# A change to a kernel

A Trainium2 kernel in Tile. Each change is traced through the code before it is run; then its result is given, and at the end why.

## The inputs

From the reference program:

~~~python
D_MODEL = 1024
BATCH = 1
SEQ = 512
DEPTH = 2
DEC_BATCH = 8
DEC_SEQ = 4
PAST_LEN = 4096
PAGE_SIZE = 128
N_AB = (DEPTH + 1) // 2
N_SSD = DEPTH // 2
ML_HEADS = 4
ML_DK = D_MODEL // 16
ML_DV = D_MODEL // 8
ML_QK = ML_HEADS * ML_DK
ML_V = ML_HEADS * ML_DV
GLA_HEADS = 4
GLA_DK = D_MODEL // 16
GLA_DV = D_MODEL // 8
GLA_QK = GLA_HEADS * GLA_DK
GLA_V = GLA_HEADS * GLA_DV
GLA_RANK = 16
GLA_TAU = 16.0
MIX_WIDTH = ML_V + GLA_V
AB_SPLITS = (ML_QK, ML_QK, ML_V, ML_V, ML_HEADS, ML_HEADS,
             GLA_QK, GLA_QK, GLA_V, GLA_V, GLA_RANK)
AB_IN = 2 * ML_QK + 2 * ML_V + 2 * ML_HEADS + 2 * GLA_QK + 2 * GLA_V + GLA_RANK
SSD_INNER = 2 * D_MODEL
SSD_HEADDIM = 64
SSD_HEADS = SSD_INNER // SSD_HEADDIM
SSD_STATE = 128
SSD_GROUPS = 4
SSD_HPG = SSD_HEADS // SSD_GROUPS
SSD_CONV = 4
SSD_CONV_DIM = SSD_INNER + 2 * SSD_GROUPS * SSD_STATE
SSD_IN = SSD_INNER + SSD_CONV_DIM + SSD_HEADS
D_FF = 4 * D_MODEL
CHUNK = 64
DN_ALPHA = (2 * DEPTH) ** 0.25
~~~

The reference program's inputs, by name, type and shape:

~~~text
x_prompt: float32 [1, 512, 1024]
x_sample: float32 [8, 4, 1024]
state_mlstm_C: float32 [1, 8, 4, 64, 128]
state_mlstm_n: float32 [1, 8, 4, 64]
state_mlstm_m: float32 [1, 8, 4]
state_gla_S: float32 [1, 8, 4, 64, 128]
state_ssd_h: float32 [1, 8, 32, 64, 128]
state_ssd_conv: float32 [1, 8, 3, 3072]
ab_w_in: float32 [1, 1024, 3096]
ab_ig_bias: float32 [1, 4]
ab_fg_bias: float32 [1, 4]
ab_ml_norm: float32 [1, 512]
ab_gla_wa2: float32 [1, 16, 256]
ab_gla_ba: float32 [1, 256]
ab_gla_norm: float32 [1, 512]
ab_w_out: float32 [1, 1024, 1024]
ssd_w_in: float32 [1, 1024, 5152]
ssd_conv_w: float32 [1, 4, 3072]
ssd_conv_b: float32 [1, 3072]
ssd_dt_bias: float32 [1, 32]
ssd_a_log: float32 [1, 32]
ssd_d: float32 [1, 32]
ssd_norm: float32 [1, 2048]
ssd_w_out: float32 [1, 2048, 1024]
mlp_w1: float32 [2, 1024, 4096]
mlp_w2: float32 [2, 4096, 1024]
ln_mix_g: float32 [2, 1024]
ln_mix_b: float32 [2, 1024]
ln_mlp_g: float32 [2, 1024]
ln_mlp_b: float32 [2, 1024]
~~~

## The kernel

This version passes the check below. Parts that the changes do not touch are left out, as marked.

~~~python
from contextlib import ExitStack, nullcontext
import numpy as np
import concourse.bass as bass
import concourse.tile as tile
from concourse import mybir
from concourse._compat import with_exitstack
F32 = mybir.dt.float32
F32R = mybir.dt.float32r
U32 = mybir.dt.uint32
AF = mybir.ActivationFunctionType
ALU = mybir.AluOpType
AX = mybir.AxisListType
PSUM = bass.MemoryType.PSUM
P = 128
D = 1024
KT = 8
NP = 512
NB, LS = 8, 4
NS = NB * LS
T = NP + NS
TH = T // 2
PB = NP - TH
HALVES = ((0, TH), (TH, T))
ALPHA = 4.0 ** 0.25
EPS = 1e-5
BIG = 1e38
# ... lines 27 to 33 stand in the diff
    i = np.arange(P)
    c["ident"] = np.eye(P)
    for L in LEVELS:
        s, t = i[:, None], i[None, :]
        m = (s // (2 * L) == t // (2 * L)) & (s % (2 * L) < L) & (t % (2 * L) >= L)
        c[f"lv{L}"] = m[:, i % (2 * L) >= L]
    c["hm"] = np.stack([i < 64, i >= 64], 1)
    hs = np.zeros((P, 2, P))
    for h in range(4):
        hs[h, h // 2, (h % 2) * 64:(h % 2) * 64 + 64] = 1
    c["hfeat"] = hs
# ... lines 45 to 61 left out
    off, cols = {}, []
    n = 0
    for k, v in c.items():
        v = np.asarray(v, np.float32).reshape(P, -1)
        off[k] = (n, v.shape[1])
        n += v.shape[1]
        cols.append(v)
    return off, np.ascontiguousarray(np.concatenate(cols, 1)), sel.astype(np.float32)
COFF, CONSTS, SEL = _consts()
def _sconsts():
    i = np.arange(P)
# ... lines 73 to 79 stand in the diff
        n += v.shape[1]
        cols.append(np.asarray(v, np.float32))
    return off, np.ascontiguousarray(np.concatenate(cols, 1)), np.repeat(r[None], 32, 0).astype(np.float32)
SOFF, SCONSTS, SRMASK = _sconsts()
class WeightStream:
    def __init__(self, tc, raw, hl, bufs):
        self.tc, self.nc, self.raw, self.hl, self.bufs = tc, tc.nc, raw, hl, bufs
        self.blocks, self.tiles, self.done, self.used = [], [], 0, 0
        self.extra, self.extra_phase, self.extra_bufs, self.turn = None, None, 0, 0
    def plan(self, phase, src):
        self.blocks.append((phase, src))
    def lend(self, pool, phase, bufs):
        self.extra, self.extra_phase, self.extra_bufs = pool, phase, bufs
    def _emit(self):
# ... lines 94 to 102 left out
        with self.tc.high_priority():
# ... lines 104 to 106 left out
            lo = pool.tile([P, kt, P], F32R, tag="wlo", name="wlo")
# ... lines 108 to 110 left out
    def ahead(self, n):
        while self.done < n:
            self._emit()
    def next(self):
        look = self.bufs + (self.extra_bufs if self.extra_phase is not None else 0)
        while self.done < len(self.blocks) and len(self.tiles) < self.used + look:
# ... lines 117 to 122 left out
def trunk_kernel(ctx, tc, a, stages=("ab", "mlp0", "ssd", "mlp1")):
    nc = tc.nc
    V, S, G, TE = nc.vector, nc.scalar, nc.gpsimd, nc.tensor
    cst = ctx.enter_context(tc.tile_pool(name="cst", bufs=1))
# ... lines 127 to 135 stand in the diff
    for st in stages:
        if st == "ab":
            for w in [a["ab_gate"]] + [a["ab_in"][b] for b in range(24)]:
                ws.plan("ab", w)
            for b in range(8):
                ws.plan("abo", a["ab_out"][b])
        elif st == "ssd":
            for w in [a["ssd_dt"]] + [a["ssd_in"][b] for b in range(40)]:
                ws.plan("ssd", w)
# ... lines 145 to 161 left out
    def split(hi, lo, src):
        S.copy(hi, src)
        V.tensor_tensor(lo, src, hi.bitcast(F32), ALU.subtract)
    def take_x(pool, bufs=12):
        for h in range(2):
            ws.ahead(h + 1)
            with tc.high_priority():
                for k in range(0, KT, 2):
                    t = pool.tile([P, 2, TH], F32, tag="ft", name="xin", bufs=bufs)
                    nc.sync.dma_start(out=t, in_=a["xT"][h, :, k:k + 2])
                    split(xh[h][:, k:k + 2], xl[h][:, k:k + 2], t)
        ws.ahead(3)
        nc.sync.dma_start(out=lnp, in_=a["lnp"])
    def new_xf(pool, src):
        for h in range(2):
            xf[h] = pool.tile([P, KT, TH], F32, name=f"xf{h}", bufs=1)
# ... lines 178 to 184 stand in the diff
        q[0][0] = next(q[0][1], None)
        if q[0][0] is None:
            q.pop(0)
    def tick():
        for q in lanes.values():
            if q and q[0][0] > 0:
                q[0][0] -= 1
            elif q:
                advance(q)
    def flush():
        while any(lanes.values()):
            for q in lanes.values():
                if q:
# ... lines 198 to 205 stand in the diff
        for k in range(k0, k0 + kt):
            rh, rl = rhs(k, hf)
            for wt, rt in ((hi, rh), (hi, rl), (lo, rh)):
                tick()
                last[0] = TE.matmul(ps[:, :TH], wt[:, k, :], rt, start=i == 0, stop=i == n - 1).ins
                i += 1
        if evac is not None:
            with tc.high_priority():
                evac(hf, ps[:, :TH])
    def xrhs(k, hf):
        return xh[hf][:, k, :], xl[hf][:, k, :]
    def phase(ntile, rhs, kt, evac, head=0, tail=0, after=None):
        def group(ms):
            wt = [ws.next() for _ in ms]
            for hf in range(2):
                for m, w in zip(ms, wt):
                    dense(w, rhs, kt, hf, lambda h, p, m=m: evac(m, h, p))
                if after is not None and ms[-1] == ntile - 1:
                    after(hf)
# ... lines 225 to 266 left out
        S.activation(rs, rs, AF.Exp, scale=-0.5)
# ... lines 268 to 280 left out
    def mlp(l, pool, xp, out):
        for c in range(4):
            hid = {}
            def ev1(m, hf, ps):
# ... lines 285 to 287 left out
                c0, c1 = HALVES[hf]
# ... lines 289 to 292 left out
            def hrhs(k, hf):
                c0, c1 = HALVES[hf]
# ... lines 295 to 301 left out
    def ab(pool):
        take_x(pool)
        con = pool.tile([P, CONSTS.shape[1]], F32, name="con", bufs=1)
        nc.sync.dma_start(out=con, in_=a["consts"])
        def C(k, pat=None, **kw):
            o, n = COFF[k]
            v = con[:, o:o + n]
            return v.rearrange(pat, **kw) if pat else v
        ident = C("ident")
        hm = C("hm")
        hfeat = C("hfeat", "p (q c) -> p q c", q=2)
        hstk, i4, hmask, seqm = C("hstk"), C("i4"), C("hmask"), C("seqm")
        selr = pool.tile([P, 4, P], F32R, name="selr", bufs=1)
        selt = pool.tile([P, 4, P], F32, tag="sc", name="selt", bufs=4)
        nc.sync.dma_start(out=selt, in_=a["sel"])
        S.copy(selr, selt)
        prm = pool.tile([P, 13], F32, name="prm", bufs=1)
# ... lines 319 to 330 left out
        def sc(name, shape=(P, NP)):
            return pool.tile(list(shape), F32, tag="sc", name=name, bufs=4)
        def small(name, shape, tag=None, bufs=1):
            return pool.tile(list(shape), F32, tag=tag or name, name=name, bufs=bufs)
        def rows_bc(r):
            S.copy(rb[0:4], r)
            V.tensor_tensor(rb[32:36], r, rb[0:4].bitcast(F32), ALU.subtract)
        def row_bc(h):
            p = pm("rowbc")
            for j in range(2):
# ... lines 341 to 350 stand in the diff
        def tokmajor(key, h):
            x = fm[key + "v", h]
            if h == 0:
                vt[key] = pool.tile([P, 4, 4, 130], F32, tag="vt", name="vt", bufs=2)
                G.memset(vt[key][:, :, :, 128:], 1.0)
                vraw[key] = pool.tile([P, 4, NS], F32, tag="vs", name="vs", bufs=1)
            yield W["v"]
            p = pm("vtr")
            for b in range(4):
                TE.transpose(p[:, b * P:(b + 1) * P], x[:, b * P:(b + 1) * P], ident)
            S.copy(vt[key][:, :, h, :128], p.rearrange("p (b c) -> p b c", b=4))
# ... lines 362 to 371 left out
        def evac(m, hf, ps):
            key = order[m]
            c0, c1 = HALVES[hf]
# ... lines 375 to 396 left out
            if hf == 1:
                ready.add(key)
        order = [("gate", 0)] + [(k, i) for k, n in (("gq", 2), ("gk", 2), ("gv", 4), ("mq", 2), ("mk", 2),
                                                     ("mv", 4), ("gg", 4), ("mo", 4)) for i in range(n)]
        def head_out(mx, key, h, sT, enm=None):
            pp = [pm("num"), pm("num")]
            w = 128 if enm is None else 130
            num = [pp[i // 2][:, 130 * (i % 2):130 * (i % 2) + w] for i in range(4)]
            st = small("bst", [P, 4, 6], bufs=2)
            mv = small("bmv", [P, 4, 2], bufs=2)
            for i in range(4):
# ... lines 408 to 413 stand in the diff
            f = small("hf", [P, 4], bufs=2)
            nb = small("hb", [P, 4], bufs=2)
            if enm is None:
                S.activation(f, var, AF.Ln, bias=epsc)
                S.activation(f, f, AF.Exp, scale=-0.5)
# ... lines 419 to 431 left out
            hn = sc("hn")
# ... lines 433 to 442 left out
        def finish(mx, kk, hf):
            c0, c1 = HALVES[hf]
# ... lines 445 to 466 left out
        def sample(key, q_, ksT, kstk, w, wl0, cols, den):
# ... lines 468 to 477 left out
            c0 = []
# ... lines 479 to 505 left out
            for q in range(2):
                G.tensor_tensor(c0[q], c0[q], wl0[:, q, :, None].broadcast_to([P, NB, 128]), ALU.mult)
                nn = small("nn", [P, NB])
                for b0, b1 in ((0, 3), (3, 6), (6, 8)):
                    nb = b1 - b0
# ... lines 511 to 530 left out
            sq = small("ssq", [P, P])
# ... lines 532 to 551 left out
        def gla_decay():
            gla["A"] = []
            for q in range(2):
                A = ft("A")
                t = ft("lat")
                for hf in range(2):
                    c0, c1 = HALVES[hf]
# ... lines 559 to 568 left out
        def gla_scores():
# ... lines 570 to 573 left out
            A, Q, K = gla["A"], [fm["gq", i] for i in range(2)], [fm["gk", i] for i in range(2)]
# ... lines 575 to 583 left out
            for q in range(2):
# ... lines 585 to 589 left out
                for e in range(2):
# ... lines 591 to 594 left out
                    V.tensor_tensor(sT[:, e, 0:4], p.rearrange("p (b c) -> p b c", b=4),
                                    ident[:, None, :].broadcast_to([P, 4, P]), ALU.mult)
                for L in LEVELS[::-1] + (128, 256):
                    z = zk[n % 2]
                    n += 1
                    nb = NP // (2 * L)
# ... lines 601 to 607 stand in the diff
                    m = max(L, 64)
                    zq = pool.tile([P, 256 // m, 2, m], F32, tag="zq", name="zq", bufs=2)
                    for e in range(2):
# ... lines 611 to 615 left out
                    yield W["lev"]
                    if L <= 128:
# ... lines 618 to 621 left out
                        pv = p.rearrange("p (b e t) -> p e b t", e=2, t=m)
# ... lines 623 to 636 left out
                kd = sc("kd")
# ... lines 638 to 646 left out
            for L, mk in ((0, "seye"), (1, "sl1"), (2, "sl2")):
                z = skz[L % 2]
                zq = small("szq", [P, 2, NS])
                for q in range(2):
                    As, Qs, Ks = A[q][:, NP:], Q[q][:, NP:], K[q][:, NP:]
                    if L:
                        F = small("sF", [P, NS])
# ... lines 654 to 676 left out
            V.tensor_scalar(t, gla["A"][q][:, NP - 1:NP], 1.0 / 16, None, ALU.mult)
# ... lines 678 to 688 left out
        def gla_samples():
            A, K = gla["A"], [fm["gk", i] for i in range(2)]
# ... lines 691 to 711 left out
        ml = {}
# ... lines 713 to 760 left out
            cols = pool.tile([P, 4, 68], F32, name="cols", bufs=1)
# ... lines 762 to 780 left out
        def ml_head(h):
# ... lines 782 to 785 left out
                ml["E"] = pool.tile([P, 2, 10, P], F32, tag="sT", name="E", bufs=2)
# ... lines 787 to 796 left out
            K, Q = fm["mk", q], fm["mq", q]
# ... lines 798 to 826 left out
        def ml_samples():
            sv = ml["sv"]
            K, Q = [fm["mk", i] for i in range(2)], [fm["mq", i] for i in range(2)]
# ... lines 830 to 838 left out
            E = small("sE", [P, NS])
            V.tensor_scalar(E, sv[:, 32:64], sv[:, 0:1], 0.0, ALU.add, ALU.min)
            S.activation(E, E, AF.Exp)
            V.tensor_tensor(E, E, C("smask"), ALU.mult)
# ... lines 843 to 878 left out
        heads = [ws.next() for _ in range(HEAD)]
# ... lines 880 to 890 left out
        for hf in range(2):
            for m, w in enumerate(tails, len(order) - 4):
                dense(w, xrhs, KT, hf, lambda h, p, m=m: evac(m, h, p))
            if hf == 0:
                flush()
            finish(gla, 4, hf)
            finish(ml, 0, hf)
    def ssd_consts(pool):
        con = pool.tile([P, SCONSTS.shape[1]], F32, name="scon", bufs=1)
        nc.sync.dma_start(out=con, in_=a["sconsts"])
        prm = pool.tile([P, 24 * 5 + 16 + 16 + 2], F32, name="sprm", bufs=1)
        nc.sync.dma_start(out=prm, in_=a["ssd_prm"])
# ... lines 903 to 922 stand in the diff
        dtb, al = prm[:32, 152:153], prm[:32, 153:154]
        ncp = pool.tile([P, 24, 3], F32, name="ncp", bufs=1)
# ... lines 925 to 932 stand in the diff
        sb = {}
        TQ = T // 4
        def ev_dt(hf, ps):
# ... lines 936 to 939 left out
            for q in range(2):
                r = slice(64 * hf + 32 * q, 64 * hf + 32 * q + 32)
                x = ps[:32, q * TQ:(q + 1) * TQ]
                V.tensor_scalar(sb["v"][r], x, dtb, 0.0, ALU.add, ALU.max)
                S.activation(sb["e"][r], x, AF.Abs, bias=dtb)
        def dt_rows():
            v, e, s_, p_ = (sb[n] for n in "vesp")
# ... lines 947 to 961 left out
            S.activation(nA, al, AF.Exp)
            s_, v = rows[96:128], dw
# ... lines 964 to 968 left out
            S.activation(s_, cs, AF.Exp)
            nc.sync.dma_start(out=d_ecs, in_=s_)
            dl = pool.tile([32, 12], F32, name="dl", bufs=1)
# ... lines 972 to 978 stand in the diff
                                c3[:, :, l - 1:l].broadcast_to([32, n, l]), c3, ALU.subtract)
# ... lines 980 to 991 stand in the diff
                if hf == 0:
                    ci = st["ci"] = cpool.tile([P, NC], F32, tag="ci", name="ci", bufs=2)
                    G.memset(ci[:, 0:3], 0.0)
                    G.tensor_copy(ci[:, NX:].rearrange("p (b t) -> p b t", t=7)[:, :, 0:3], cv0[:, m])
                    S.copy(ci[:, 3:3 + TH], ps)
                    return
                ci = st["ci"]
                S.copy(ci[:, 3 + TH:NX], ps[:, :PB])
                cis = ci[:, NX:].rearrange("p (b t) -> p b t", t=7)
                S.copy(cis[:, :, 3:7], ps[:, PB:].rearrange("p (b t) -> p b t", t=LS))
            def post():
# ... lines 1003 to 1008 left out
                S.activation(acc[:, :n], ci[:, :n], AF.Identity, scale=cw[:, m, 0:1], bias=cw[:, m, 4:5])
                for w in range(1, 4):
                    V.scalar_tensor_tensor(acc[:, :n], ci[:, w:w + n], cw[:, m, w:w + 1], acc[:, :n], ALU.mult, ALU.add)
                v4 = acc[:, NX:].rearrange("p (b t) -> p b t", t=7)[:, :, :LS]
                o4 = out[:, NP:].rearrange("p (b t) -> p b t", t=LS)
# ... lines 1014 to 1016 left out
                V.scalar_tensor_tensor(o4, o4, 1.0, v4, ALU.add, ALU.mult)
            return ev, post
        Y, sqs, tanh = [None] * 4, {}, [None]
# ... lines 1020 to 1025 stand in the diff
                TE.transpose(p[:, b * P:(b + 1) * P], Bf[:, b * P:(b + 1) * P], ident)
            S.copy(Bt[:, 0:4], p.rearrange("p (b c) -> p b c", b=4))
# ... lines 1028 to 1119 stand in the diff
                th = ypool.tile([P, TH], F32, tag="zt", name="zt", bufs=3)
                with tc.issue_after(tanh[0]) if g == 3 else nullcontext():
                    t = S.activation(th, ps, AF.Tanh, scale=0.5).ins
                if g == 2 or (j, hf) == (3, 1):
                    tanh[0] = t
                V.scalar_tensor_tensor(th, th, 1.0, ps, ALU.add, ALU.mult)
                y = Y[g][:, j, c0:c1]
                G.tensor_tensor(y, y, th, ALU.mult)
            return ev
        def squares(g):
            for hf, (c0, c1) in enumerate(HALVES):
                sq = sqs[g, hf] = ypool.tile([P, TH], F32, name=f"sq{g}{hf}", bufs=1)
# ... lines 1132 to 1136 left out
        def norms(gs):
            ps = {}
# ... lines 1139 to 1147 left out
        def parts(g, hi, lo):
            for hf, (c0, c1) in enumerate(HALVES):
                for j in range(4):
                    y, w = Y[g][:, j, c0:c1], ng[:, 4 * g + j:4 * g + j + 1]
                    h = hi(j, hf) if callable(hi) else hi[:, j, c0:c1]
                    if lo is None or callable(hi):
                        S.activation(h, y, AF.Identity, scale=w)
                    if lo is not None:
                        l = lo(j, hf) if callable(lo) else lo[:, j, c0:c1]
                        V.scalar_tensor_tensor(l, y, w, h.bitcast(F32), ALU.mult, ALU.subtract)
        def one(ev):
# ... lines 1159 to 1165 stand in the diff
            evs = [ev_conv(m, out) for m, out in ((16 + g, Bf), (20 + g, Cf)) + tuple((4 * g + j, Y[g][:, j]) for j in range(4))]
            if g == 0:
                evs = [(ev_dt, dt_rows)] + evs
                wt = ahead or [(ws.next(), None) for _ in range(HEAD)]
                for hf in range(2):
                    for (w, ps), (ev, post) in zip(wt, evs):
                        if hf == 0 and ps is not None:
                            with tc.high_priority():
                                ev(hf, ps[:, :TH])
                        else:
                            dense(w, xrhs, KT, hf, ev)
                        if hf == 1:
                            post()
                evs = evs[HEAD:]
            for ev, post in evs:
# ... lines 1181 to 1200 stand in the diff
                        dense(w, xrhs, KT, hf, ev_z(g, j))
            squares(g)
            if g == 2:
                norms((0, 1))
            if g == 0:
                parts(0, yh[0], None)
        return Y, yh, sqs, parts, norms
    def ssd_out(Y, yh, sqs, parts, norms, pool, xp, ypool):
# ... lines 1209 to 1211 left out
        yh.append(pool.tile([P, 4, T], F32R, name="yh1", bufs=1))
        parts(1, yh[1], None)
        lows.append(ypool.tile([P, 4, T], F32R, tag="Y", name="yl1", bufs=4))
        parts(1, yh[1], lows[1])
        def add(g):
            res = residual(g == 0)
            def ev(m, hf, ps):
                t = pool.tile([P, TH], F32, tag="ot", name="ot", bufs=2)
                V.tensor_tensor(t, ps, sqs[g, hf], ALU.mult)
                res(m, hf, t)
            return ev
        def rhs(k, hf):
            s_ = slice(*HALVES[hf])
# ... lines 1225 to 1241 left out
    spill, ahead = a["xT"], None
    left = ctx.enter_context(ExitStack())
    while n < len(stages):
        st = stages[n]
        src = spill
        with ExitStack() as stk:
            if st == "ssd":
                right = stk.enter_context(ExitStack())
                ypool = right.enter_context(tc.tile_pool(name="ssdy", bufs=1, side="right", reuse_waits="tile"))
                dram = right.enter_context(tc.tile_pool(name="ssdd", bufs=1, space=bass.MemoryType.DRAM))
                if n == 0:
                    consts = ssd_consts(left.enter_context(tc.tile_pool(name="ssdc", bufs=1, reuse_waits="tile")))
                with tc.tile_pool(name="ssd", bufs=1, reuse_waits="tile") as pool:
# ... lines 1255 to 1261 stand in the diff
                        tc.manual_schedule(engines={mybir.EngineType.PE}):
                    ab(pool)
                if "ssd" in stages:
                    consts = ssd_consts(left.enter_context(tc.tile_pool(name="ssdc", bufs=1, reuse_waits="tile")))
            xp = stk.enter_context(tc.tile_pool(name=f"x{n}", bufs=1, side="right" if st == "ab" else "left", reuse_waits="tile"))
# ... lines 1267 to 1273 stand in the diff
                    phase(8, xrhs, KT, residual(True, xp), tail=TAIL, after=lambda hf: launch(layernorm(hf, 0, xp)))
                n += 1
            elif st == "ssd":
                with tc.tile_pool(name="ssdo", bufs=1, reuse_waits="tile") as pool, \
                        tc.tile_pool(name="hlxs", bufs=2, reuse_waits="tile") as hlx:
                    ws.lend(hlx, "ssdo", 2)
                    ssd_out(*out, pool, xp, ypool)
                right.close()
                n += 1
            if n < len(stages) and stages[n].startswith("mlp"):
                with tc.tile_pool(name=stages[n], bufs=1, reuse_waits="tile") as pool, \
                        tc.tile_pool(name="hlxm" + stages[n], bufs=HLX, reuse_waits="tile") as hlx:
                    ws.lend(hlx, stages[n], HLX)
                    mlp(int(stages[n][3]), pool, xp, a["yT"] if n + 1 == len(stages) else None)
                    if n + 1 < len(stages):
                        ws.lend(None, None, 0)
                        ahead = [(ws.next(), psd.tile([P, 512], F32, tag="d", name="psd") if m < 3 else pm("psd"))
                                 for m in range(HEAD)]
                        for w, ps in ahead:
                            dense(w, xrhs, KT, 0, None, ps=ps)
# ... lines 1294 to 1300 stand in the diff
                for h in range(2):
                    nc.gpsimd.dma_start(out=spill[h], in_=xf[h])
            elif not stages[-1].startswith("mlp"):
                flush()
                for h in range(2):
                    nc.sync.dma_start(out=a["yT"][h], in_=xf[h])
def _blocks(w, cols):
    k, n = w.shape
    return w.reshape(k // P, P, n // cols, cols).transpose(2, 1, 0, 3)
def _cols(v):
    return v.reshape(-1, P).T
def layout(i):
# ... lines 1313 to 1320 left out
    sp = dict(mq=(0, 256), mk=(256, 512), mv=(512, 1024), mo=(1024, 1536), mi=(1536, 1540), mf=(1540, 1544),
# ... lines 1322 to 1329 left out
    prm = np.zeros((P, 13), w.dtype)
# ... lines 1331 to 1353 left out
    o["ssd_out"] = np.concatenate([_blocks(w[:D], P), _blocks(w[D:], P)], 0)
    prm = np.zeros((P, 154), w.dtype)
    prm[:, :120] = np.concatenate([i["ssd_conv_w"][0], i["ssd_conv_b"]], 0).reshape(5, 24, P).transpose(2, 1, 0).reshape(P, 120)
    prm[:, 120:136] = _cols(i["ssd_norm"][0])
    prm[:, 136:152] = _cols(np.repeat(i["ssd_d"][0], 64))
# ... lines 1359 to 1369 stand in the diff
    st = lambda v: v.transpose(2, 1, 0, 3).reshape(1, NB, 4, 64, P)
    return dict(y_prompt=y[:NP].reshape(1, NP, D), y_sample=y[NP:].reshape(NB, LS, D),
                p_C=r["p_C"].transpose(1, 0, 2).reshape(1, 1, 4, 64, P), p_n=r["p_n"].T.reshape(1, 1, 4, 64),
                p_m=r["p_m"].reshape(1, 1, 4), p_S=r["p_S"].transpose(1, 0, 2).reshape(1, 1, 4, 64, P),
# ... lines 1374 to 1380 stand in the diff
          "s_C", "s_n", "s_m", "s_S", "s_h", "s_conv")
def kernel(**inputs):
    import concourse.bacc as _bacc
    from concourse.bass_utils import run_bass_kernel_spmd as _run
    nc = _bacc.Bacc("TRN2", target_bir_lowering=False, num_devices=1)
    arrays = layout({k: np.asarray(v) for k, v in inputs.items()})
# ... lines 1387 to 1393 left out
    return tuple(np.ascontiguousarray(out[k]) for k in _ORDER)
~~~

## The check

Each version is built for the chip and then run in the instruction-level simulator with its race detector on. The run must end, and the outputs must be finite and agree with the reference within bounds. A version can fail by a data race, a semaphore race, a deadlock, NaN or inf, wrong values, a read of memory that it has not written, or a refusal by the build. The simulator fills memory that was never written with NaN and refuses most reads of bytes that still belong to an earlier tile. Tile gives a tile its slot at its first write; tiles of one tag take their slots in the order in which the code first writes them, while other ready work may be reordered; a deadlock over slots is found when the kernel is built.

## Change 1, to the kernel above

~~~diff
--- before.py
+++ after.py
@@ -27,7 +27,7 @@
 HLB, HLX = 5, 4
 HEAD, TAIL = 5, 5
 LNW = 8, 24, 50
-W = dict(dec=12, gates=60, sc=12, lev=16, v=8, kd=8, out=20, end=12, c0=20, u=10, s=12, ml=14)
+W = dict(dec=12, gates=240, sc=12, lev=10, v=8, kd=8, out=20, end=12, c0=20, u=10, s=12, ml=12, dt=200, sg=30, sx=11, sq=4)
 LEVELS = (64, 32, 16, 8, 4, 2, 1)
 def _consts():
     c = {}
@@ -73,7 +73,7 @@
     s, t = np.arange(P)[:, None] % 32, np.arange(32)[None]
     r = np.ones(T); r[:NP:P] = 0; r[NP::LS] = 0
     c = dict(ident=np.eye(P), causal=i[:, None] <= i[None], smask=(s // LS == t // LS) & (s <= t),
-             seqm=s // LS == np.arange(NB)[None])
+             seqm=s // LS == np.arange(NB)[None], seye=s == t)
     off, cols, n = {}, [], 0
     for k, v in c.items():
         off[k] = (n, v.shape[1])
@@ -127,9 +127,12 @@
     raw = ctx.enter_context(tc.tile_pool(name="raw", bufs=3))
     hl = ctx.enter_context(tc.tile_pool(name="hl", bufs=HLB))
     psd = ctx.enter_context(tc.tile_pool(name="psd", bufs=3, space=PSUM))
-    psm = ctx.enter_context(tc.tile_pool(name="psm", bufs=5, space=PSUM))
+    psm = ctx.enter_context(tc.tile_pool(name="psm", bufs=1, space=PSUM))
     def pm(name):
-        return psm.tile([P, 512], F32, tag="m", name=name)
+        turn[0] += 1
+        k = spare[0] and turn[0] % 5 == 0
+        return psm.tile([P, 512], F32, tag="k" if k else "m", name=name, bufs=1 if k else 4)
+    turn, spare = [0], [True]
     S.preload_act_table_set("natural_log_exp_and_others")
     dpool = ctx.enter_context(tc.tile_pool(name="dpool", bufs=1, space=bass.MemoryType.DRAM))
     ws = WeightStream(tc, raw, hl, HLB)
@@ -178,7 +181,10 @@
             if src is not None:
                 S.dma_start(out=xf[h], in_=src[h])
     lanes, last = {}, [None]
-    turn, wide = [0], [False]
+    ready = set()
+    def need(*keys):
+        while not ready.issuperset(keys):
+            yield 0
     def launch(gen, lane="norm"):
         lanes.setdefault(lane, []).append([next(gen), gen])
     def advance(q):
@@ -198,8 +204,7 @@
                     advance(q)
     def dense(w, rhs, kt, hf, evac, k0=0, ps=None):
         if ps is None:
-            turn[0] += 1
-            ps = pm("psd") if wide[0] and turn[0] % 2 else psd.tile([P, 512], F32, tag="d", name="psd")
+            ps = psd.tile([P, 512], F32, tag="d", name="psd")
         n = kt * 3
         i = 0
         hi, lo = w
@@ -341,10 +346,6 @@
                 TE.matmul(p[:, 256 * j:256 * j + 256], selr[:, h], rb[:, 256 * j:256 * j + 256], start=True, stop=True)
             return p
         gate = ft("gate")
-        ready = set()
-        def need(*keys):
-            while not ready.issuperset(keys):
-                yield 0
         fm = {}
         vt = {}
         vraw = {}
@@ -408,6 +409,7 @@
                 for j in range(i + 1):
                     TE.matmul(num[i], sT[:, i] if j == i else sT[:, (4, 7, 9)[j] + i - j - 1], vt[key][:, j, h, :w],
                               start=j == 0, stop=j == i)
+            for i in range(4):
                 V.bn_stats(st[:, i], num[i][:, :128])
                 V.bn_aggr(mv[:, i], st[:, i])
             mean, var = mv[:, :, 0], mv[:, :, 1]
@@ -601,7 +603,7 @@
                     Av = A[q][:, :NP].rearrange("p (n u l) -> p n u l", u=2, l=L)
                     F = sc("F")
                     Fv = F.rearrange("p (n u l) -> p n u l", u=2, l=L)
-                    V.tensor_tensor(F.rearrange("p (n c) -> p n c", n=nb), A[q][:, :NP].rearrange("p (n c) -> p n c", n=nb),
+                    G.tensor_tensor(F.rearrange("p (n c) -> p n c", n=nb), A[q][:, :NP].rearrange("p (n c) -> p n c", n=nb),
                                     Av[:, :, 0, L - 1:L].broadcast_to([P, nb, 2 * L]), ALU.subtract)
                     S.activation(Fv[:, :, 1], Fv[:, :, 1], AF.Exp, scale=1.0 / 16)
                     S.activation(Fv[:, :, 0], Fv[:, :, 0], AF.Exp, scale=-1.0 / 16)
@@ -903,20 +905,17 @@
         V.tensor_scalar(prm[:, :136], prm[:, :136], 0.5, None, ALU.mult)
         cv0 = pool.tile([P, 24, NB, 3], F32, name="cv0", bufs=1)
         nc.sync.dma_start(out=cv0, in_=a["conv0"])
-        xz = []
-        for i in range(2):
-            t = pool.tile([P, 8, P], F32, name=f"xz{i}", bufs=1)
-            G.memset(t, 0.0)
-            xz.append(t)
-        return con, prm, cv0, xz
+        Cm = pool.tile([P, NB * 68], F32R, name="Cm", bufs=1)
+        G.memset(Cm.bitcast(F32), 0.0)
+        return con, prm, cv0, Cm
     def ssd(pool, ypool, dram, right, ahead, consts):
         conv = ExitStack()
         cpool = conv.enter_context(tc.tile_pool(name="conv", bufs=1, side="right", reuse_waits="tile"))
-        con, prm, cv0, xz = consts
+        con, prm, cv0, Cm = consts
         def C(k):
             o, n = SOFF[k]
             return con[:, o:o + n]
-        ident, causal, smask, seqm = C("ident"), C("causal"), C("smask"), C("seqm")
+        ident, causal, smask, seqm, seye = C("ident"), C("causal"), C("smask"), C("seqm"), C("seye")
         cw = prm[:, :120].rearrange("p (m w) -> p m w", w=5)
         ng, dsk = ypool.tile([P, 16], F32, name="ng", bufs=1), prm[:, 136:152]
         V.tensor_copy(ng, prm[:, 120:136])
@@ -925,8 +924,11 @@
         NX = 3 + NP
         NC = NX + 7 * NB
         rows = pool.tile([P, T], F32, tag="E", name="rows", bufs=2)
-        cols = pool.tile([P, 5, 96], F32, name="scols", bufs=1)
-        dec = pool.tile([P, 32, 12], F32, name="dec", bufs=1)
+        cols = pool.tile([P, 5, 64], F32, name="scols", bufs=1)
+        ncs = pool.tile([P, 5, 32], F32, name="ncs", bufs=1)
+        ecs = pool.tile([64, 32], F32, name="ecs", bufs=1)
+        dec = pool.tile([P, 32, 4], F32, name="dec", bufs=1)
+        decs = pool.tile([P, 16, NB], F32, name="decs", bufs=1)
         d_cs = dram.tile([32, T], F32, name="d_cs")
         d_ecs = dram.tile([32, T], F32, name="d_ecs")
         d_dec = dram.tile([32, 12], F32, name="d_dec")
@@ -972,7 +974,9 @@
             V.tensor_copy(dl[:, 0:4], s_[:, 127:NP:P])
             V.tensor_copy(dl[:, 4:12], s_[:, NP + LS - 1::LS])
             nc.sync.dma_start(out=d_dec, in_=dl)
-            S.dma_start(out=dec, in_=d_dec[None].broadcast_to([P, 32, 12]))
+            S.dma_start(out=dec, in_=d_dec[None, :, 0:4].broadcast_to([P, 32, 4]))
+            for e in range(2):
+                S.dma_start(out=decs[64 * e:64 * e + 64], in_=d_dec[None, e::2, 4:].broadcast_to([64, 16, NB]))
             for o, n, l in ((0, 4, P), (NP, NB, LS)):
                 c3 = cs[:, o:o + n * l].rearrange("p (n l) -> p n l", l=l)
                 V.tensor_tensor(v[:, o:o + n * l].rearrange("p (n l) -> p n l", l=l),
@@ -980,12 +984,18 @@
             S.activation(v, v, AF.Exp)
             V.tensor_tensor(dw, v, dt, ALU.mult)
         def dt_cols():
+            yield W["dt"]
             p1, p2 = pm("rt"), pm("rt2")
             for b in range(4):
                 TE.transpose(p1[:, b * 96:(b + 1) * 96], rows[:96, b * P:(b + 1) * P], ident[:96, :96])
             TE.transpose(p2[:NS, :96], rows[:96, NP:], ident[:96, :96])
-            V.tensor_copy(cols[:, 0:4], p1[:, :384].rearrange("p (b c) -> p b c", b=4))
-            V.tensor_copy(cols[:NS, 4], p2[:NS, :96])
+            for o, b, q in ((slice(0, P), slice(0, 4), p1[:, :384].rearrange("p (b c) -> p b c", b=4)),
+                            (slice(0, NS), slice(4, 5), p2[:NS, None, :96])):
+                V.tensor_copy(cols[o, b], q[:, :, 32:])
+                V.tensor_scalar(ncs[o, b], q[:, :, :32], -1.0, None, ALU.mult)
+            for e in range(2):
+                S.activation(ecs[NS * e:NS * e + NS], ncs[:NS, 4], AF.Exp, scale=-1.0)
+            ready.add("dt")
         def ev_conv(m, out):
             st = {}
             def ev(hf, ps):
@@ -1020,6 +1030,8 @@
         def group(g, Bf, Cf):
             X = Y[g]
             heads = slice(8 * g, 8 * g + 8)
+            yield W["sg"]
+            yield from need("dt")
             Bt = pool.tile([P, 5, P], F32, tag="Bt", name="Bt", bufs=1)
             p = pm("Btp")
             for b in range(4):
@@ -1028,92 +1040,130 @@
             p = pm("Bts")
             TE.transpose(p[:NS, :P], Bf[:, NP:], ident)
             S.copy(Bt[:NS, 4], p[:NS, :P])
-            hT = None
-            xts = {}
-            for b in range(5):
+            states, tls = [None], {}
+            def scores(b):
                 n = P if b < 4 else NS
                 tk = slice(b * P, b * P + n)
                 E = pool.tile([P, 8, P], F32, tag="E", name="E", bufs=2)
                 E = E[:n, :, :n]
                 S.dma_start(out=E, in_=d_cs[heads, tk][None].broadcast_to([n, 8, n]))
-                ec = pool.tile([P, 4, P], F32, tag="ec", name="ec", bufs=2)
-                if b > 0:
+                ec = None
+                if b in (1, 2, 3):
+                    ec = pool.tile([P, 4, P], F32, tag="ec", name="ec", bufs=2)
                     for e in range(2):
-                        S.dma_start(out=ec[64 * e:64 * e + 64, :, :n],
-                                    in_=d_ecs[8 * g + e:8 * g + 8:2, tk][None].broadcast_to([64, 4, n]))
+                        S.dma_start(out=ec[64 * e:64 * e + 64], in_=d_ecs[8 * g + e:8 * g + 8:2, tk][None].broadcast_to([64, 4, n]))
                 p = pm("xt")
                 for j in range(4):
                     TE.transpose(p[:n, j * P:(j + 1) * P], X[:, j, tk], ident)
-                pv = p[:n].rearrange("p (j e c) -> p j e c", j=4, e=2)
-                z = xz[b % 2]
-                dtc = cols[:n, b, 32 + 8 * g:40 + 8 * g].rearrange("p (j e) -> p j e", e=2)
-                for e in range(2):
-                    V.tensor_tensor(z[:n, e::2, 64 * e:64 * e + 64], pv[:, :, e], dtc[:, :, e, None].broadcast_to([n, 4, 64]), ALU.mult)
+                c = pm("cb")
+                TE.matmul(c[:n, :n], Bf[:, tk], Cf[:, tk], start=True, stop=True)
+                z = pool.tile([P, 512], F32, tag="z", name="z", bufs=2)
                 xw = pool.tile([P, 512], F32, tag="xw", name="xw", bufs=2)
-                V.tensor_tensor(xw[:n].rearrange("p (h c) -> p h c", h=8), p[:n].rearrange("p (h c) -> p h c", h=8),
-                                cols[:n, b, 64 + 8 * g:72 + 8 * g, None].broadcast_to([n, 8, 64]), ALU.mult)
+                for o, k in ((z, 0), (xw, 32)):
+                    V.tensor_tensor(o[:n].rearrange("p (h c) -> p h c", h=8), p[:n].rearrange("p (h c) -> p h c", h=8),
+                                    cols[:n, b, k + 8 * g:k + 8 + 8 * g, None].broadcast_to([n, 8, 64]), ALU.mult)
+                cb = pool.tile([P, P], F32, tag="cb", name="cb", bufs=2)
+                V.tensor_tensor(cb[:n, :n], c[:n, :n], causal if b < 4 else smask[:NS], ALU.mult)
                 for r in range(8):
-                    V.tensor_scalar(E[:, r], E[:, r], cols[:n, b, 8 * g + r:8 * g + r + 1], 0.0, ALU.subtract, ALU.min)
-                S.activation(E, E, AF.Exp)
-                p = pm("cb")
-                TE.matmul(p[:n, :n], Bf[:, tk], Cf[:, tk], start=True, stop=True)
-                cb = pool.tile([P, P], F32, tag="cb", name="cb", bufs=2)
-                V.tensor_tensor(cb[:n, :n], p[:n, :n], causal if b < 4 else smask[:NS], ALU.mult)
-                G.tensor_tensor(E, E, cb[:n, None, :n].broadcast_to([n, 8, n]), ALU.mult)
-                yp = pm("yp")
-                ypv = yp[:, :4 * n].rearrange("p (j t) -> p j t", j=4)
-                for j in range(4):
-                    for e in range(2):
-                        TE.matmul(ypv[:, j], z[:n, 2 * j + e], E[:, 2 * j + e], start=e == 0, stop=e == 1)
-                ip = None
-                if b in (1, 2, 3):
+                    S.activation(E[:, r], E[:, r], AF.Exp, bias=ncs[:n, b, 8 * g + r:8 * g + r + 1])
+                V.scalar_tensor_tensor(E, E, 1.0, cb[:n, None, :n].broadcast_to([n, 8, n]), ALU.min, ALU.mult)
+                tls[b] = E, ec, z, xw
+            def state(b):
+                E, ec, z, xw = tls[b]
+                tk = slice(b * P, b * P + P)
+                hT = states[0]
+                if b > 0:
                     ip = pm("ip")
                     for j in range(4):
                         TE.matmul(ip[:, j * P:(j + 1) * P], hT[:, j * P:(j + 1) * P], Cf[:, tk], start=True, stop=True)
-                if b < 4:
-                    sp = pm("sp")
-                    TE.matmul(sp, Bt[:, b], xw, start=True, stop=True)
-                    hn = pool.tile([P, 512], F32, tag="hT", name="hT", bufs=2)
-                    if b == 0:
-                        S.copy(hn, sp)
-                    else:
-                        G.tensor_tensor(hn.rearrange("p (h c) -> p h c", h=8), hT.rearrange("p (h c) -> p h c", h=8),
-                                        dec[:, heads, b:b + 1].broadcast_to([P, 8, 64]), ALU.mult)
-                        V.tensor_tensor(hn, hn, sp, ALU.add)
-                    hT = hn
-                    if b == 3:
-                        nc.sync.dma_start(out=a["p_h"][g], in_=hT)
+                    V.tensor_tensor(ec, ec, ip.rearrange("p (j t) -> p j t", j=4), ALU.mult)
+                sp = pm("sp")
+                TE.matmul(sp, Bt[:, b], xw, start=True, stop=True)
+                hn = pool.tile([P, 512], F32, tag="hT", name="hT", bufs=2)
+                if b == 0:
+                    S.copy(hn, sp)
                 else:
-                    Bs = pool.tile([96, P], F32R, tag="Bs", name="Bs", bufs=1)
-                    Xs = pool.tile([96, 512], F32R, tag="Xs", name="Xs", bufs=1)
-                    for o, s_, d in ((Bs, Bt[:NS, 4], 1), (Xs, xw[:NS], 2)):
-                        S.copy(o[0:32], s_)
-                        other, lo = (o[64:96], o[32:64]) if d == 1 else (o[32:64], o[64:96])
-                        S.copy(other, s_)
-                        V.tensor_tensor(lo, s_, o[0:32].bitcast(F32), ALU.subtract)
-                    Bm = pool.tile([96, NB, P], F32R, tag="Bm", name="Bm", bufs=1)
-                    G.tensor_tensor(Bm, Bs.bitcast(F32)[:, None, :].broadcast_to([96, NB, P]),
-                                    seqm[:96, :, None].broadcast_to([96, NB, P]), ALU.mult)
-                    ip = pm("ips")
-                    ipv = ip[:, :P].rearrange("p (j t) -> p j t", j=4)
-                    for q in range(NB):
-                        h0 = pool.tile([P, 512], F32, tag="h0", name="h0", bufs=5)
-                        nc.sync.dma_start(out=h0, in_=a["h0"][g, q])
-                        for j in range(4):
-                            TE.matmul(ipv[:, j, LS * q:LS * q + LS], h0[:, j * P:(j + 1) * P], Cf[:, NP + LS * q:NP + LS * q + LS],
-                                      start=True, stop=True)
-                        G.tensor_tensor(h0.rearrange("p (h c) -> p h c", h=8), h0.rearrange("p (h c) -> p h c", h=8),
-                                        dec[:, heads, 4 + q:5 + q].broadcast_to([P, 8, 64]), ALU.mult)
-                        sp = pm("sps")
-                        TE.matmul(sp, Bm[:, q], Xs, start=True, stop=True)
-                        V.tensor_tensor(h0, h0, sp, ALU.add)
-                        nc.gpsimd.dma_start(out=a["s_h"][g, q], in_=h0)
+                    G.tensor_tensor(hn.rearrange("p (h c) -> p h c", h=8), hT.rearrange("p (h c) -> p h c", h=8),
+                                    dec[:, heads, b:b + 1].broadcast_to([P, 8, 64]), ALU.mult)
+                    V.tensor_tensor(hn, hn, sp, ALU.add)
+                states[0] = hn
+                if b == 3:
+                    nc.sync.dma_start(out=a["p_h"][g], in_=hn)
+            def outputs(b, its=None):
+                E, ec, z, xw = tls.pop(b)
+                n = P if b < 4 else NS
+                tk = slice(b * P, b * P + n)
+                yp = pm("yp")
+                ypv = yp[:, :4 * n].rearrange("p (j t) -> p j t", j=4)
+                if its is not None:
+                    for j in range(4):
+                        TE.matmul(ypv[:, j], its[:, j * P:(j + 1) * P], seye[:64], start=j == 0, stop=False)
+                for j in range(4):
+                    for e in range(2):
+                        r = 2 * j + e
+                        TE.matmul(ypv[64 * e:64 * e + 64, j], z[:n, 64 * r:64 * r + 64], E[:, r],
+                                  start=its is None, stop=its is None or j == 3)
                 for j in range(4):
                     S.mul(X[:, j, tk], X[:, j, tk], dsk[:, 4 * g + j:4 * g + j + 1])
                 V.tensor_tensor(X[:, :, tk], X[:, :, tk], ypv, ALU.add)
-                if ip is not None:
-                    V.tensor_tensor(ec[:, :, :n], ec[:, :, :n], ip[:, :4 * n].rearrange("p (j t) -> p j t", j=4), ALU.mult)
-                    G.tensor_tensor(X[:, :, tk], X[:, :, tk], ec[:, :, :n], ALU.add)
+                if ec is not None:
+                    G.tensor_tensor(X[:, :, tk], X[:, :, tk], ec, ALU.add)
+            scores(0)
+            yield W["sx"]
+            for b in range(4):
+                state(b)
+                yield W["sx"]
+                scores(b + 1)
+                yield W["sx"]
+                outputs(b)
+                yield W["sx"]
+            xw = tls[4][3]
+            Bs = pool.tile([96, P], F32R, tag="Bs", name="Bs", bufs=1)
+            Xs = pool.tile([96, 512], F32R, tag="Xs", name="Xs", bufs=1)
+            for o, s_, d in ((Bs, Bt[:NS, 4], 1), (Xs, xw[:NS], 2)):
+                S.copy(o[0:32], s_)
+                other, lo = (o[64:96], o[32:64]) if d == 1 else (o[32:64], o[64:96])
+                S.copy(other, s_)
+                V.tensor_tensor(lo, s_, o[0:32].bitcast(F32), ALU.subtract)
+            Cs = Cf[:, NP:].rearrange("p (q l) -> p q l", l=LS)
+            Cd = Cm.rearrange("p (q r) -> p q r", r=68)
+            S.copy(Cd[:, :, :LS], Cs)
+            V.tensor_tensor(Cd[:, :, NS:NS + LS], Cs, Cd[:, :, :LS].bitcast(F32), ALU.subtract)
+            it = psm.tile([P, 512], F32, tag="k", name="it", bufs=1)
+            for q in range(NB):
+                h0 = pool.tile([P, 512], F32, tag="h0", name="h0", bufs=2)
+                nc.sync.dma_start(out=h0, in_=a["h0"][g, q])
+                if q % 2 == 0:
+                    hn = pool.tile([P, 2, 512], F32, tag="h0n", name="h0n", bufs=2)
+                    nc.sync.dma_start(out=hn, in_=a["h0n"][g, q // 2])
+                    Bm = pool.tile([96, 2, P], F32R, tag="Bm", name="Bm", bufs=2)
+                    for k in range(2):
+                        S.activation(Bm[:, k], Bs.bitcast(F32), AF.Identity, scale=seqm[:96, q + k:q + k + 1])
+                for i in range(2):
+                    hs = pool.tile([P, 2, 256], F32R, tag="hs", name="hs", bufs=2)
+                    split(hs[:, 0], hs[:, 1], h0[:, 256 * i:256 * i + 256])
+                    yield W["sq"]
+                    for k in range(2):
+                        TE.matmul(it[:64, 256 * i:256 * i + 256], Cm[:, 64 * q:64 * q + 64], hs[:, k],
+                                  start=q == 0 and i == 0 and k == 0, stop=q == NB - 1 and k == 1)
+                if q % 2 == 1:
+                    for i in range(2):
+                        sp = pm("sps")
+                        spv = sp.rearrange("p (j k n) -> p j k n", j=2, k=2)
+                        for j in range(2):
+                            m = 2 * i + j
+                            TE.matmul(sp[:, 256 * j:256 * j + 256], Xs[:, m * P:(m + 1) * P], Bm.rearrange("p k n -> p (k n)"),
+                                      start=True, stop=True)
+                            for k in range(2):
+                                h = hn[:, k, m * P:(m + 1) * P]
+                                V.scalar_tensor_tensor(h, h, decs[:, 4 * g + m, q - 1 + k:q + k], spv[:, j, k], ALU.mult, ALU.add)
+                    nc.gpsimd.dma_start(out=a["s_h"][g, q // 2], in_=hn)
+            its = pool.tile([64, 512], F32, tag="xw", name="its", bufs=2)
+            V.tensor_tensor(its.rearrange("p (h c) -> p h c", h=8), it[:64].rearrange("p (h c) -> p h c", h=8),
+                            ecs[:, heads, None].broadcast_to([64, 8, 64]), ALU.mult)
+            yield W["sx"]
+            outputs(4, its)
+            ready.add(("Y", g))
         def ev_z(g, j):
             def ev(hf, ps):
                 c0, c1 = HALVES[hf]
@@ -1159,7 +1209,12 @@
             w = ws.next()
             for hf in range(2):
                 dense(w, xrhs, KT, hf, ev)
+        def done(g):
+            while ("Y", g) not in ready:
+                advance(lanes["ssd"])
         for g in range(4):
+            if g >= 2:
+                done(g - 2)
             Bf = pool.tile([P, T], F32, tag="fm", name="Bf", bufs=4)
             Cf = pool.tile([P, T], F32, tag="fm", name="Cf", bufs=4)
             Y[g] = ypool.tile([P, 4, T], F32, tag="Y", name="Y", bufs=4)
@@ -1181,20 +1236,21 @@
                 one(ev)
                 post()
             if g == 0:
-                with tc.issue_after(last[0]):
-                    dt_cols()
+                launch(dt_cols(), "dt")
             if g == 3:
                 conv.close()
-            group(g, Bf, Cf)
+            launch(group(g, Bf, Cf), "ssd")
         hpool = right.enter_context(tc.tile_pool(name="ssdh", bufs=1, side="right", reuse_waits="tile"))
         yh = [hpool.tile([P, 4, T], F32R, name="yh0", bufs=1)]
         nc.sync.dma_start(out=a["p_conv"], in_=ncp)
         nc.sync.dma_start(out=a["s_conv"], in_=cv0)
         for g in range(4):
             if g < 3:
+                done(g)
                 for j in range(4):
                     one(ev_z(g, j))
             else:
+                flush()
                 wt = [ws.next() for _ in range(4)]
                 for hf in range(2):
                     for j, w in enumerate(wt):
@@ -1255,7 +1311,10 @@
                     if n == 0:
                         with tc.tile_pool(name="xin", bufs=1) as p2:
                             take_x(p2, 2)
-                    out = ssd(pool, ypool, dram, right, ahead, consts)
+                    spare[0] = False
+                    with tc.manual_schedule(engines={mybir.EngineType.PE}):
+                        out = ssd(pool, ypool, dram, right, ahead, consts)
+                    spare[0] = True
                 left.close()
             if st == "ab":
                 with tc.tile_pool(name="ab", bufs=1, reuse_waits="tile") as pool, \
@@ -1267,7 +1326,6 @@
             new_xf(xp, src)
             order = stk.enter_context(ExitStack())
             order.enter_context(tc.manual_schedule(engines={mybir.EngineType.PE}))
-            wide[0] = False
             if st == "ab":
                 with tc.tile_pool(name="hlxa", bufs=HLX, reuse_waits="tile") as hlx:
                     ws.lend(hlx, "abo", HLX)
@@ -1294,7 +1352,6 @@
                     flush()
                 n += 1
             order.close()
-            wide[0] = False
             ws.lend(None, None, 0)
             if n < len(stages):
                 spill = dpool.tile([2, P, KT, TH], F32, name="spill", bufs=1)
@@ -1359,11 +1416,12 @@
     prm[:32, 152], prm[:32, 153] = i["ssd_dt_bias"][0], i["ssd_a_log"][0]
     o["ssd_prm"] = prm
     o["conv0"] = i["state_ssd_conv"][0].reshape(NB, 3, 24, P).transpose(3, 2, 0, 1)
+    o["h0n"] = i["state_ssd_h"][0].reshape(NB // 2, 2, 4, 4, P, P).transpose(2, 0, 4, 1, 3, 5).reshape(4, NB // 2, P, 2, 512)
     o["h0"] = i["state_ssd_h"][0].reshape(NB, 4, 512, P).transpose(1, 0, 3, 2)
     return {k: np.ascontiguousarray(v) for k, v in o.items()}
 OUTS = dict(yT=(2, P, KT, TH), p_C=(P, 2, P), p_n=(P, 2), p_m=(4, 1), p_S=(P, 2, P),
             s_C=(P, 2, NB, P), s_n=(P, 2, NB), s_m=(4, NB), s_S=(P, 2, NB, P),
-            p_h=(4, P, 512), s_h=(4, NB, P, 512), p_conv=(P, 24, 3), s_conv=(P, 24, NB, 3))
+            p_h=(4, P, 512), s_h=(4, NB // 2, P, 2, 512), p_conv=(P, 24, 3), s_conv=(P, 24, NB, 3))
 def unlayout(r):
     y = r["yT"].transpose(0, 3, 2, 1)
     y = y.reshape(T, D)
@@ -1374,7 +1432,7 @@
                 s_C=st(r["s_C"]), s_n=r["s_n"].transpose(2, 1, 0).reshape(1, NB, 4, 64),
                 s_m=r["s_m"].T.reshape(1, NB, 4), s_S=st(r["s_S"]),
                 p_h=r["p_h"].transpose(0, 2, 1).reshape(1, 1, 32, 64, P),
-                s_h=r["s_h"].transpose(1, 0, 3, 2).reshape(1, NB, 32, 64, P),
+                s_h=r["s_h"].reshape(4, NB // 2, P, 2, 4, P).transpose(1, 3, 0, 4, 2, 5).reshape(1, NB, 32, 64, P),
                 p_conv=r["p_conv"].transpose(2, 1, 0).reshape(1, 1, 3, 3072),
                 s_conv=r["s_conv"].transpose(2, 3, 1, 0).reshape(1, NB, 3, 3072))
 _ORDER = ("y_prompt", "y_sample", "p_C", "p_n", "p_m", "p_S", "p_h", "p_conv",
~~~

### Trace

1. Hunks in order.
- `W`: new yield weights `dt, sg, sx, sq`.
- `_sconsts`: adds `seye` [128,32], equal to 1 where `p % 32 == t`.
- `psm`: tag "m" gets 4 banks and tag "k" gets 1. `pm` takes "k" every fifth call while `spare[0]` is set.
- `ready` and `need` move to kernel scope. `wide` is removed.
- `head_out`: `bn_stats` moves to a second loop. GLA `F` subtract moves to GpSimd.
- `xz` is replaced by `Cm` [128,544] F32R, set by `G.memset(Cm.bitcast(F32), 0.0)`.
- New tiles `cols` [P,5,64], `ncs`, `ecs`, `dec` [P,32,4], `decs` [P,16,8]. The last two are loaded from `d_dec`.
- `dt_cols` and `group` become generators, with `scores/state/outputs`. The sample path uses `it` (tag "k"), `hs`, `h0n`, `Bm` and `its` (tag "xw").
- `done(g)`, `launch`, and `manual_schedule` on PE around `ssd`.
- Host side: `h0n` and a new `s_h` layout.

2. PSUM space. psd 3 + m 4 + k 1 = 8 banks, which is the full count and the same as before. In `ssd`, `spare[0] = False`, so `it` alone uses "k". An `ahead` tile in "k" is evacuated by `ev(hf, ps[:, :TH])` at g=0, before the first `it`.

3. Small hunks. The GpSimd `F` operands come from `sc` and `ft`, both SBUF. `head_out` holds two banks whatever the loop order. `ready` keys `"dt"` and `("Y", g)` differ from the AB keys such as `("gate", 0)`.

4. Signs in `scores`. The old form was `exp(min(E - c, 0))` with c taken from row columns 0:32. The new form is `exp(E + ncs)` with `ncs = -c`, then `min(.,1)`, then `* cb`.
- `cols` columns 0:32 are now dt (old 32:64) and 32:64 are dw (old 64:96). This matches `(z, 0), (xw, 32)`.
- `ecs = Exp(ncs, scale=-1) = exp(cs)`, written to partitions 0:32 and 32:64.

5. Can the exponential overflow now that the clamp follows it? E[s,r,t] = cs_t − cs_s. The scan resets at `r[:NP:P] = 0`, so cs spans 128 tokens. It is a log decay, since `d_ecs` holds `Exp(cs)` and serves as the decay.
- For t < s the argument is positive and equals the decay summed over up to 127 tokens.
- fp32 exp overflows above about 88.7, which needs a mean dt·|A| of 0.70 per token.
- The values of `ssd_a_log` and `ssd_dt_bias` are not printed. With 32 heads, a fast head that crosses 0.70 is plausible.
- The Exp instruction would then write +inf into E. `min(inf, 1.0)` gives 1, and the masked `cb` of 0 gives 0, so the outputs stay finite.
- The inf still exists in SBUF between the two instructions, where the old code never produced one. This stays open as "inf on the way".

6. `it` accumulation. Only q=0, i=0, k=0 has `start`. The Trainium skill, "PSUM — Partial Sum Buffer", states that such a matmul clears the bits over the whole bank on the quadrants written, and that a later group on disjoint columns overwrites where the bit is clear.
- Partitions 0:64 cover quadrants 0 and 1. i=1, k=0 overwrites columns 256:512, and all later matmuls add.
- Window q is `Cm[:, 64q:64q+64]`. The hi part sits at 68q..68q+3, window offset 4q. The lo part sits at 68q+32, offset 4q+32.
- q=7: the window is 448..511, hi is at 476 (offset 28) and lo at 508..511 (offset 60).
- q=1: the window is 64..127. It holds 68 and 100, while entry 2 starts at 136, outside it.
- Rows 4q+l and 32+4q+l therefore hold the hi and lo products.

7. Who writes `Cm` as an F32R operand? Columns 68q..+3 and 68q+32..+35 come from `S.copy` and `V.tensor_tensor` with F32R outputs. The zero columns come from a memset through an F32 view. All 544 columns are written before the first read. The Trainium skill does not say whether an fp32-typed writer may feed a float32r matmul, so a refusal is possible but does not follow from the printed lines.

8. `outputs(4, its)`, n=32.
- j=0 starts and clears the bank on all 4 quadrants. j=1..3 overwrite columns 32..127.
- `seye[:64]` folds the hi and lo rows together. The `z·E` matmuls then add on partitions 0:64 and 64:128.
- The flags are unusual: `stop` comes only at j==3, on half-partition outputs, against a start over 128 partitions. The arithmetic follows the written bits correctly.
- For b<4 each matmul has start and stop and writes its own columns and quadrants.
- All operands start at partition 0, which is a single row tile, and two column tiles may share a bank.

9. Slots, in the order scores0, state0, scores1, outputs0, state1, scores2, outputs1, and so on.
- Tag "E" has 2 slots and is shared with `rows`. E0 takes the free slot. E1 needs `rows` released, and its last reader is the `dt_cols` transposes, emitted before `need("dt")` passes. E2 needs E0, whose last reader `outputs(0)` is already emitted.
- `z` follows the same pattern.
- ec1 and ec2 fill both slots. ec3, in scores(3), needs ec1, released by `outputs(1)`, which comes earlier.
- xw3 is freed in state(3), so `its` coexists with xw4.
- `h0`, `hs`, `h0n` and `Bm` have readers emitted before the second-next write.
- Tag "m": `dt_cols` holds 2, and scores holds `xt` and `cb`. Each of these banks has its VectorE readers emitted inside the same call.

10. Tag "fm" has 4 slots. Bf and Cf for g=0 and g=1 fill them, and `done(g - 2)` emits all readers of group g−2 before group g writes.
- At g=2, `done(0)` spins on `need("dt")` unless lane "dt" has run.
- Lane "dt" has 200 ticks. The remaining g=0 blocks plus g=1's six blocks at 2×24 = 48 ticks each (288) exceed that, so `dt_cols` has been emitted.
- `done(g)` precedes `ev_z`, and `flush()` covers g=3.

11. State update.
- `sp[:, 256j:]` has partitions (e,c) and columns (k,n).
- `decs[64e.., m', q]` is head 2m'+e, and index `4*g+m` gives head 8g+2m+e.
- For `h0n`, the reshape (q2,k,g,m,p,n) is transposed to (g,q2,p,k,m,n). `unlayout` returns (q2,k,g,m,p,n), so the two agree.
- Each `scalar_tensor_tensor` has one PSUM input.
- The `decs` DMA has 64×16 runs of 8 elements, far under the descriptor limit.

12. SBUF per partition, in KiB.
- Added: z 4, h0n 8, hs 4, Cm 2.1, ncs/ecs/decs about 1.3.
- Removed: xz 8, h0 6, Bm 2, cols/dec 1.6.
- Net growth is about 2 KiB. The pool totals are left out, so no sum can be formed.

13. Weighing. Indices, written bits and slot orders close in steps 6 and 8–11, and no fault is certain on every schedule.
- A build refusal (step 7, space) would be met first, but no printed line establishes it.
- The remaining concrete hazard is the Exp before its clamp in step 5. It depends on unprinted input values and would put inf into E in the first `scores` call with a fast head.
- For a pass, the closing line would be `V.scalar_tensor_tensor(E, E, 1.0, ..., ALU.min, ALU.mult)`, which repairs the value only after the inf is written.
- The forecast is an inf on the way, with a pass close behind.

Verdict before the run: it produces NaN or inf (chance of passing: 40 in 100).

### Result

The version produced NaN or inf.

~~~text
NonfiniteError: dt.float32@E_9349_set+768:[[1024, 128], [1, 128]]_acted has 20 nonfinite elements, 0.1220703125%
~~~

## Trying a fix

Step 5 found this fault. Offset 768 is `E[:, 6]`, at 128 columns per head, and `acted` marks the Exp output. The 20 nonfinite elements are 0.1220703125% of 128 × 128. The repair caps the exponent at 0 before `AF.Exp`.

~~~diff
--- before.py
+++ after.py
@@ -1066,5 +1066,6 @@
                 V.tensor_tensor(cb[:n, :n], c[:n, :n], causal if b < 4 else smask[:NS], ALU.mult)
                 for r in range(8):
-                    S.activation(E[:, r], E[:, r], AF.Exp, bias=ncs[:n, b, 8 * g + r:8 * g + r + 1])
+                    V.tensor_scalar(E[:, r], E[:, r], ncs[:n, b, 8 * g + r:8 * g + r + 1], 0.0, ALU.add, ALU.min)
+                S.activation(E, E, AF.Exp)
                 V.scalar_tensor_tensor(E, E, 1.0, cb[:n, None, :n].broadcast_to([n, 8, n]), ALU.min, ALU.mult)
                 tls[b] = E, ec, z, xw
~~~

The sum with `ncs` is capped at 0 before Exp, so no element of `E` can exceed 1, masked ones included. The later minimum with 1.0 stays and changes nothing. No tile, bank or slot is added, and the order on TensorE stays. The remaining risk is a later fault that the stop hid, in the sample path, its accumulation flags or the new layouts; those index checks closed in steps 6, 8 and 11. Chance of passing: 83 in 100.

The patched version stopped with an error in the simulator.

~~~text
RuntimeError: I-9262: start=False matmul into it_9102 outside an open accumulation group in that PSUM bank (none started, already stopped, or the data belongs to another group): missing start=True?
~~~

### A second try, on top of the first

The run got past Exp; another fault, likely hidden by the first, now shows. It refuses I-9262, a `start=False` matmul into `it_9102`. At q=7, `stop=q == NB - 1 and k == 1` is already true for i=0, k=1. That closes the bank's only group, and i=1, k=0 then writes without a start. Counted from `it` with one number per tile and instruction, that matmul is 160 later, which is 9262. The stop belongs on the last matmul, i=1, k=1. `outputs(4, its)` has the same slip: the j=3, e=0 matmul stops the bank before e=1. There a separate group for each `(j, e)`, opened by the `its` matmul on the same 64 partitions and closed by the `z` matmul, serves whether groups are kept by bank or by quadrant.

~~~diff
--- before.py
+++ after.py
@@ -1097,12 +1097,11 @@
                 yp = pm("yp")
                 ypv = yp[:, :4 * n].rearrange("p (j t) -> p j t", j=4)
-                if its is not None:
-                    for j in range(4):
-                        TE.matmul(ypv[:, j], its[:, j * P:(j + 1) * P], seye[:64], start=j == 0, stop=False)
                 for j in range(4):
                     for e in range(2):
                         r = 2 * j + e
+                        if its is not None:
+                            TE.matmul(ypv[64 * e:64 * e + 64, j], its[:, 64 * r:64 * r + 64], seye[:64], start=True, stop=False)
                         TE.matmul(ypv[64 * e:64 * e + 64, j], z[:n, 64 * r:64 * r + 64], E[:, r],
-                                  start=its is None, stop=its is None or j == 3)
+                                  start=its is None, stop=True)
                 for j in range(4):
                     S.mul(X[:, j, tk], X[:, j, tk], dsk[:, 4 * g + j:4 * g + j + 1])
@@ -1147,5 +1146,5 @@
                     for k in range(2):
                         TE.matmul(it[:64, 256 * i:256 * i + 256], Cm[:, 64 * q:64 * q + 64], hs[:, k],
-                                  start=q == 0 and i == 0 and k == 0, stop=q == NB - 1 and k == 1)
+                                  start=q == 0 and i == 0 and k == 0, stop=q == NB - 1 and i == 1 and k == 1)
                 if q % 2 == 1:
                     for i in range(2):
~~~

The group in `it` now stays open until its last matmul. In `outputs(4, its)` each pair starts, adds and stops on one set of columns and partitions, and a later start clears bits but keeps finished data. The columns `64 * r` equal `j * P + 64 * e`, so the sums are unchanged. Four more small matmuls per group are added, but no tile or bank. Values of the new sample path remain unproven. Chance of passing: 84 in 100.

The patched version passed the check.

The run confirms that the exponent cap and the stop on i=1, k=1 pass together; it was not run on a chip. The patch removes both faults that the check reports. "has the same slip" is not shown by any printed run: e=1 writes partitions 64:128, other quadrants than e=0, and nothing follows in the first two, so only a check that keeps one group for the whole bank would refuse the old flags. That hunk, untested alone, costs four more matmuls per group. Also given up is the move of the add from VectorE into ScalarE's bias, with the clamp left to `V.scalar_tensor_tensor`.

## Why change 1 failed

The rule for the first fault comes from the message: a nonfinite result of a ScalarE `activation` (`acted`) stops the run, whatever follows it. Before the change, `ALU.subtract, ALU.min` with 0.0 stood ahead of the Exp and kept its argument at or below 0. The change moved the clamp behind the Exp.

The second rule comes from the second message: in the simulator, a matmul with `start=False`, called with the arguments used here, needs a group that is still open in its PSUM bank. The two column halves of `it` share one start, so they must share one stop, on the last matmul of both.

On a chip the following `ALU.min` with 1.0 would turn +inf into 1, and the zero in `cb` would mask it. The Trainium skill, "PSUM — Partial Sum Buffer", says that the flag for the last matmul has no observable effect; the written bits would still be set, and the matmul would add. So likely only the checker objects to either fault (not run).

The trace in hindsight. The forecast was right. Step 5 decided it, with the positive argument cs_t − cs_s and the inf between Exp and `ALU.min`. It rested on a guess about unprinted `ssd_a_log` and `ssd_dt_bias`, which the message confirms.

Step 6 followed the start flag and the written bits, and these hold, but it did not follow `stop=q == NB - 1 and k == 1`, which is true once for each i. The second fault lay there.

Step 8 is false in "All operands start at partition 0": the outputs `ypv[64 * e:64 * e + 64, j]` start at partition 64 for e = 1. The SBUF inputs all start at 0.

Step 10 is false in "The remaining g=0 blocks plus": `launch(dt_cols(), "dt")` stands after the loop over all of g=0's blocks, so none of them remain to count. The 288 ticks of g=1 alone exceed 200, so its conclusion holds.

The failing version got past the build, so the doubts in steps 7, 8 and 12 (`Cm` memset through an F32 view, `stop` flags, space) caused no refusal there. Step 12 rested on left-out pool totals. The printed runs do not show how the simulator takes step 8's flags: the patched version replaced them.

To carry over. When a change moves a clamp or causal mask from before an Exp to after it, bound the Exp's argument on the entries that are masked later. A difference of cumulative log decays is positive there and can pass 88.7 within a 128-token block. Where several column ranges of a PSUM bank, all on the same partitions, share one start, follow the stop flag too: it belongs on the last matmul of all of them.
